# A change to a kernel

A Trainium2 kernel in raw Bass. Each change is traced through the code before it is run; then its result is given, and at the end why.

## The inputs

From the reference program:

~~~python
D_MODEL = 1024
BATCH = 1
SEQ = 256
DEPTH = 2
GRID_W = 64
CTX_LEN = 256
D_FF = 2816
CONV_WIDTH = 31
CONV_PAD = (CONV_WIDTH - 1) // 2
N_Q_HEADS = 16
N_KV_HEADS = 4
HEAD_DIM = 64
WINDOW = 128
BLOCK = 128
ROPE_BASE = 10000.0
NORM_EPS = 1e-6
N_MOD = 9
N_CONV_LAYERS = (DEPTH + 1) // 2
N_ATTN_LAYERS = DEPTH // 2
Q_DIM = N_Q_HEADS * HEAD_DIM
KV_DIM = N_KV_HEADS * HEAD_DIM
N_HEADS = D_MODEL // HEAD_DIM
MOBA_HEADS = N_HEADS // 2
DIL_HEADS = N_HEADS - MOBA_HEADS
MOBA_BLOCK = 256
MOBA_TOPK = 3
MOBA_QCHUNK = 16
DIL_PAIRS = ((128, 1), (512, 4), (2048, 16))
DIL_BLOCK = 128
NSA_HEADS = N_HEADS
NSA_GROUPS = 4
NSA_HPG = NSA_HEADS // NSA_GROUPS
NSA_CMP_LEN = 32
NSA_CMP_STRIDE = 16
NSA_CMP_HIDDEN = 2 * HEAD_DIM
NSA_SEL_BLOCK = 64
NSA_SEL_TOPN = 16
NSA_WINDOW = 512
NSA_WIN_BLOCK = 128
NSA_QCHUNK = 32
NSA_FORCE = 1.0e6
REL_BUCKETS = 32
REL_MAX_DIST = 2048
FFN_HIDDEN = -((-8 * D_MODEL) // (3 * 256)) * 256
PLE_DIM = 256
N_EVEN = (DEPTH + 1) // 2
def setup_inputs(seed=0):
    out = dict(first_inputs(seed))
    for name, value in second_inputs(seed + 1).items():
        if name != "x":
            out[name + "_2"] = value
    return out
def setup_inputs(seed=0):
    import zlib
    import numpy as np
    out = dict(_drawn_inputs(seed))
    spreads = {}
    factors = {'conv_pw1_b': 8.0,
     'conv_dw_b': 5.316,
     'conv_ln_b': 7.179,
     'conv_pw2_b': 4.038,
     'attn_sink': 8.0,
     'norm_mix_2': 8.0,
     'norm_ffn_2': 5.176,
     'norm_ple_2': 200.0,
     'qn_moba_2': 8.0,
     'kn_moba_2': 8.0,
     'qn_dil_2': 8.0,
     'kn_dil_2': 8.0,
     'qn_nsa_2': 8.0,
     'kn_cmp_2': 100.314,
     'kn_slc_2': 8.0,
     'kn_win_2': 8.0,
     'cmp_k_pos_2': 8.0,
     'cmp_k_b1_2': 64.0,
     'cmp_k_b2_2': 187.564,
     'cmp_v_pos_2': 24.371,
     'cmp_v_b1_2': 200.0,
     'cmp_v_b2_2': 64.0}
    for name, (base, spread) in spreads.items():
        noise = np.random.default_rng([zlib.crc32(name.encode()), seed]).standard_normal(out[name].shape)
        drawn = base * np.exp(spread * noise) if base else spread * noise
        out[name] = jnp.asarray(drawn.astype(out[name].dtype))
    for name, factor in factors.items():
        out[name] = (out[name] * factor).astype(out[name].dtype)
    return out
~~~

## The kernel

This version passes the check below. Parts that the changes do not touch are left out, as marked.

~~~python
from contextlib import ExitStack
import numpy as np
import concourse.bass as bass
from concourse import mybir
F32 = mybir.dt.float32
F32R = mybir.dt.float32r
ALU = mybir.AluOpType
ACT = mybir.ActivationFunctionType
AX = mybir.AxisListType
P = 128
D = 1024
DT = D // P
S = 256
HID = 2816
HT = HID // P
NH, HD, NKV = 16, 64, 4
SLAB_K, SLAB_N = 8, 256
SLAB = SLAB_K * SLAB_N
FIRST, SECOND = slice(0, SLAB // 2), slice(SLAB // 2, SLAB)
# ... lines 20 to 22 left out
EARLY, CHAIN = 2 * (CONV_W - 1), 5 * (CONV_W - 1)
BLOCK = 4
BLOCKS = -(-CONV_W // BLOCK)
# ... lines 26 to 31 stand in the diff
LOWEST = -3.0e38
def rel_bucket(dist):
    n = np.maximum(dist, 0)
    nf = np.maximum(n, 1).astype(np.float32)
    large = 16 + (np.log(nf / np.float32(16)) / np.float32(np.log(2048 / 16)) * 16).astype(np.int32)
# ... lines 37 to 50 left out
def rope_tables():
# ... lines 52 to 57 left out
    scale = HD ** -0.5
# ... lines 59 to 86 left out
VCOL = {}
_at = 0
for _name, _n in VECTORS:
    VCOL[_name] = _at
    _at += _n
NVEC = _at
NCONST = 4 * P + 2 * NCMP + 4
class Stage:
# ... lines 95 to 101 stand in the diff
    st = [Stage("start"), Stage("ada", 10)]
    both = 2 * S
    for layer in range(2):
        st += [Stage("mods", mod=0, layer=layer, gate=None if layer else False),
               Stage("norm", T=both, how="mod", mod=0)]
        st += ffn_stages(layer, both, ada=18 if layer else 22, mod=0)
        if layer == 0:
            st.insert(-1, Stage("mods", mod=0, layer=0, gate=True))
        st += [Stage("mods", mod=1, layer=layer),
               Stage("norm", T=both, how="mod", mod=1)]
        if layer == 1:
            st.insert(-1, Stage("mods", mod=2, layer=1))
        if layer == 0:
            st += [Stage("pw1", 8, T=both), Stage("conv"), Stage("pw2", 4, T=both, mod=1),
                   Stage("mods", mod=2, layer=0, gate=False),
                   Stage("norm", T=both, how="mod", mod=2),
                   Stage("up", 44, T=both, ada=22), Stage("mods", mod=2, layer=0, gate=True),
                   Stage("down", 12, T=both, mod=2)]
        else:
# ... lines 121 to 129 stand in the diff
            st += [Stage("qknorm", 6, gain=VCOL["qk_gain_nsa"]), Stage("nsakv", 5), Stage("cmp", 2),
                   Stage("att", what="nsa")]
        st += [Stage("wo", 4, T=S, mod=None),
               Stage("norm", T=S, how="gain", gain=VCOL["norm_ffn"] + DT * layer)]
        st += ffn_stages(layer, S)
        st.insert(-1, Stage("pleload", layer=layer))
        st += [Stage("pleproj", 1, layer=layer), Stage("norm", T=S, how="gain", gain=VCOL["norm_ple"] + DT * layer),
               Stage("plegate", 4, layer=layer)]
    st += [Stage("end")]
    for i, norm in enumerate(st):
# ... lines 140 to 147 left out
    made, before = 0, None
    for st in plan:
        st.made = made
        st.add0, st.up0, st.rs0 = at["add"], at["up"], at["rs"]
        st.n0, st.m0, st.g0, st.q0, st.qk0, st.att0 = at["n"], at["m"], at["g"], at["q"], at["qk"], at["att"]
        st.gp0, st.ple0 = at["gp"], at["ple"]
        st.u0, st.h0, st.sq0, st.sum0, st.std0 = at["u"], at["h"], at["sq"], at["sum"], at["std"]
# ... lines 155 to 184 left out
        if st.kind in ("down", "pw2", "wo", "ada"):
            at["sq"] += 4
            at["add"] += 4
        if st.kind in ("norm", "conv"):
# ... lines 189 to 192 left out
        if st.kind not in ("mods", "pleload", "pleproj"):
# ... lines 194 to 202 left out
class Steps:
    def __init__(self, eng, sem):
        self.eng, self.sem, self.n, self.dyn = eng, sem, 0, 0
    def done(self, ins):
        ins.then_inc(self.sem, 1)
        self.n += 1
        self.eng.wait_ge(self.sem, self.n + self.dyn)
# ... lines 210 to 222 left out
def build(nc, slabs_d, x_d, vec_d, const_d, w2_d, tab_d, hot_d, rope_d, mask_d, p_d, out_d, stop_after=None):
# ... lines 224 to 232 left out
    with ExitStack() as ctx:
        def sb(name, shape, dt=F32, where=ctx):
            return where.enter_context(nc.sbuf_tensor(name, shape, dt))
        def sem(name):
            return ctx.enter_context(nc.semaphore(name))
        x = sb("x", [P, DT, 2 * S])
        hhi = sb("hhi", [P, DT, 2 * S], F32R)
        hlo = sb("hlo", [P, DT, 2 * S], F32R)
# ... lines 241 to 244 left out
        vec = sb("vec", [P, NVEC])
        w2 = sb("w2", [P, 256])
        gate_sb = sb("gate_sb", [P, 2, 512])
        prod = sb("prod", [P, 2, 512])
        rs = sb("rs", [P, 2 * S])
# ... lines 250 to 255 left out
        eps = sb("eps", [P, 1])
        tab = sb("tab", [33, NH])
        gb = sb("gb", [P, DT, 2])
        junk = sb("junk", [P, 1])
# ... lines 260 to 265 stand in the diff
        with ExitStack() as first:
            hot = sb("hot", [33, 768], F32, first)
            lines = sb("line_rows", [NH, 768], F32, first)
# ... lines 269 to 311 left out
        ones = const[:, 2 * P:3 * P]
# ... lines 313 to 315 left out
        sq = gate_sb
        ub2 = ubuf[:, :, :, :].rearrange("p a s t -> p (a s) t")
        ub = prod[:, :, :].rearrange("p a (b c) -> p (a b) c", c=S)
        acc = ctx.enter_context(nc.psum_tensor("acc", [P, 2, 2, 512], F32))
        Mod = ctx.enter_context(nc.psum_tensor("Mod", [P, 512], F32))
        B = [Mod] + [ctx.enter_context(nc.psum_tensor(f"bank{i}", [P, 512], F32)) for i in (5, 6, 7)]
        sums = B[1]
# ... lines 323 to 335 left out
        eps_ready = sem("eps_ready")
        line_pe = sem("line_pe")
        c_ready = sem("c_ready")
        row_ready = sem("row_ready")
# ... lines 340 to 345 stand in the diff
        kd_act = sem("kd_act")
        sq_ready = sem("sq_ready")
        sq_added = sem("sq_added")
        sum_done = sem("sum_done")
        std_ready = sem("std_ready")
        rs_ready = sem("rs_ready")
        u_ready = sem("u_ready")
# ... lines 353 to 412 left out
        def raw_of(n, cols):
            return ada_raw[:, n - 2, cols] if 2 <= n < 2 + EXTRA else raw[:, n % 2, cols]
        def place(st, k):
            return (k // 2, k % 2) if st.items == 2 * DT else (k, 0)
        def conv_out(j):
            e = j - PE_TILES[0]
            return acc[:, e // 2, e % 2, :]
# ... lines 420 to 435 stand in the diff
            sp.dma_start(raw[:, 0, :], slabs_d[0]).then_inc(slab_landed[0], 16)
            sp.dma_start(raw[:, 1, :], slabs_d[1]).then_inc(slab_landed[1], 16)
# ... lines 438 to 457 left out
        @block.gpsimd
        def _(pool):
# ... lines 460 to 465 stand in the diff
            pool.sem_inc(s_free, 4)
            pool.sem_inc(pv_done, 2)
            pool.sem_inc(o_lo, 2)
            pool.sem_inc(pt_ready, 2)
            pool.sem_inc(t_ready, 4)
# ... lines 471 to 477 stand in the diff
            pool.dma_start(lines_d, lines[:, :]).then_inc(lines_done, 16)
            pool.wait_ge(lines_done, 16)
            def bias_rows(heads, kind):
                return bass.AP(skew_d.tensor, 384 * (2 * heads.start + kind) + 127,
                               [[2 * NH * 384 - 1, P], [768, len(heads)], [1, S]])
# ... lines 483 to 488 stand in the diff
                    nc.gpsimd.tensor_tensor(ub[:, k % 4, :], x[:, k, 0:S], rs[:, 0:S], ALU.mult).then_inc(u_pool, 1)
            go, skewed = 0, False
            for st in plan:
                if st.kind == "norm" and st.shared:
                    norm_share(st)
                if st.kind == "down" and not skewed:
                    skewed = True
                    pool.wait_ge(slab_used, st.n0)
                    pool.dma_start(skew_d, bass.AP(lines_d.tensor, 0, [[0, P], [1, NH * 768]])).then_inc(skew_done, 16)
# ... lines 498 to 502 left out
                if st.kind == "qknorm":
                    go += 1
                    pool.wait_ge(pool_go, go)
                    ab = st.slabs == 8
                    pool.wait_ge(skew_done, 16)
                    pool.dma_start(bt[:, 0:8, :], bias_rows(range(0, 8), 0)).then_inc(bias_landed, 16)
                    pool.dma_start(bt[:, 8:16, :], bias_rows(range(8, 16), 1 if ab else 0)).then_inc(bias_landed, 16)
# ... lines 510 to 519 left out
                if st.kind == "pleload":
                    if st.layer:
                        pool.wait_ge(p_split, 2 * st.layer)
                    pool.dma_start(ptok[:, :, :], p_d[st.layer]).then_inc(p_landed, 16)
        @block.scalar
        def _(act):
            step = Steps(act, act_step)
            act.dma_start(vec[:, :], vec_d).then_inc(vec_landed, 16)
            act.dma_start(const[:, :], const_d).then_inc(const_landed, 16)
            act.dma_start(w2[:, :], w2_d).then_inc(const_landed, 16)
            def hi(n, i=0, per=0, halves=(0, 1)):
# ... lines 531 to 536 left out
                for half in halves:
                    cols, used, ready = ((FIRST, half_used, hi_half), (SECOND, slab_used, hi_ready))[half]
                    if n >= 2:
                        act.wait_ge(used, n - 1 + i * per)
                    nc.scalar.activation(whi[:, n % 2, cols], raw_of(n, cols), ACT.Copy).then_inc(ready, 1)
            spares = iter(range(32))
            def preload(func):
                at = next(spares)
# ... lines 545 to 551 stand in the diff
                hi(0)
                hi(1)
            def ada_row(n, q, i, per):
# ... lines 555 to 558 left out
                nc.scalar.activation(arow[at:at + 4, q // 2 % 2 if per == 0 else 0, :], B[2 + q % 2][0:4, 0:SLAB_N], ACT.Copy).then_inc(row_ready, 1)
            def squares(st, first, last):
                for c in range(first, last):
                    if c >= 2:
                        act.wait_ge(sum_done, st.sum0 + c - 1)
# ... lines 564 to 571 stand in the diff
                        hi(st.n0 + 2 * p + c + 2)
                        if p == 4 and c == 0:
                            root(opening)
                        ada_row(st.n0 + 2 * p + c, st.q0 + 2 * p + c, 0, 0)
                    if p in (1, 2):
                        act.wait_ge(x_landed, 16)
                        for g in (2 * p - 2, 2 * p - 1):
                            act.wait_ge(sq_added, st.add0 + g + 1)
                            nc.scalar.activation(sq[:, :, :], x[:, 2 * g:2 * g + 2, :], ACT.Square)\
                                .then_inc(sq_ready, 1)
            def up_late(st):
                n, m = st.n0, st.m0
                with act.Fori(0, 11) as i:
# ... lines 585 to 591 left out
                    nc.scalar.activation(ghi[:, bass.ds(2 * i, 2), 0:S], prod[:, :, 0:S], ACT.Copy).then_inc(g_hi, 1)
            def up(st):
# ... lines 594 to 596 left out
                both = st.ada // 2
                act.wait_ge(lines_done, 16)
                for first, count, per in ((0, both, 4), (both, 11 - both, 2)):
# ... lines 600 to 603 left out
                    with act.Fori(0, count) as i:
# ... lines 605 to 620 left out
                        nc.scalar.activation(ghi[:, bass.ds(2 * first + 2 * i, 2), 0:st.T], prod[:, :, 0:st.T],
                                             ACT.Copy).then_inc(g_hi, 1)
            def residual(st):
                ks = st.slabs // 4
                def half(i):
                    for c in range(2):
                        for kk in range(ks):
                            if kk == ks - 1:
                                m = st.m0 + c
                                act.wait_ge(acc_free[m % 2], freed(m) + i)
                                if st.feeds:
                                    for t in range(2):
                                        g = st.feeds.gain + 2 * c + t
                                        nc.scalar.activation(hhi[:, bass.ds(2 * c + t + 4 * i, 1), 0:S],
# ... lines 635 to 650 stand in the diff
                    root(st)
                    if plan[plan.index(st) + 1].kind == "plegate":
                        preload(ACT.Sigmoid)
                    return
                x_final(act, st)
                if st is not opening:
# ... lines 657 to 664 stand in the diff
                    elif k % 2:
                        act.wait_ge(u_pool, st.up0 + k // 2 + 1)
                    else:
                        act.wait_ge(u_ready, st.u0 + k // 2 + 1)
                    c, s = (k // 2, k % 2) if st.items == 2 * DT else (k, 0)
                    dst = hhi[:, c, S * s:S * s + S]
                    if st.how == "mod":
# ... lines 672 to 679 stand in the diff
            def first_tap(j):
                w, b = VCOL["dw_w"] + CONV_W * j, VCOL["dw_b"] + j
                nc.scalar.activation(v[:, j, :].rearrange("p (s t) -> p s t", s=2), ub2[:, 2 * j:2 * j + 2, 0:S],
                                     ACT.Identity, bias=vec[:, b:b + 1], scale=vec[:, w:w + 1]).then_inc(tap0_ready, 1)
            def u_high(j):
                e = 2 * (j - PE_TILES[0])
                nc.scalar.activation(uhi[:, e:e + 2, :], ub2[:, 2 * j:2 * j + 2, :], ACT.Copy).then_inc(u_split, 1)
            def gated(st, i):
                act.wait_ge(acc_free[(st.m0 + 1) % 2], freed(st.m0 + 1) + i)
            def diagonals(b):
# ... lines 690 to 692 left out
                for t in range(BLOCK * b, min(BLOCK * b + BLOCK, CONV_W)):
                    for e in range(len(PE_TILES)):
                        at = CONV_W * e + t
                        nc.scalar.activation(diag_hi[:, t % (2 * BLOCK), e, :], ident, ACT.Copy,
                                             scale=tap_hi[:, at:at + 1].bitcast(F32))
                        ins = nc.scalar.activation(diag_lo[:, t % (2 * BLOCK), e, :], ident, ACT.Copy,
                                                   scale=tap_lo[:, at:at + 1])
                ins.then_inc(diag_ready, 1)
            def pw1(st):
# ... lines 702 to 704 left out
                for i in range(4):
# ... lines 706 to 714 left out
                    for t in range(2):
                        at = VCOL["pw1_b"] + DT + t + 2 * i
                        ins = nc.scalar.activation(gate_sb[:, t, :], acc[:, st.m0 % 2, t, :], ACT.Sigmoid,
                                                   bias=vec[:, at:at + 1])
# ... lines 719 to 723 left out
            def conv(st):
# ... lines 725 to 730 left out
                for j in PE_TILES:
                    ins = nc.scalar.activation(v[:, j, :], conv_out(j), ACT.Identity,
                                               bias=vec[:, VCOL["dw_b"] + j:VCOL["dw_b"] + j + 1])
                    if j != PE_TILES[0]:
                        ins.then_inc(acc_free[(j - PE_TILES[0]) // 2], 1)
                for c in range(DT):
                    act.wait_ge(d_ready, c + 1)
                    if c >= 2:
                        act.wait_ge(sum_done, st.sum0 + c - 1)
                    nc.scalar.activation(sq[:, c % 2, :], v[:, c, :], ACT.Square).then_inc(sq_ready, 1)
                preload(ACT.Sqrt)
                act.wait_ge(sum_done, st.sum0 + 8)
                nc.scalar.activation(rs[:, :], sums[:, :], ACT.Sqrt, bias=eps[:, 0:1], scale=1.0 / D)\
                    .then_inc(std_ready, 1)
                preload(ACT.Silu)
                for c in range(DT):
# ... lines 747 to 749 left out
                    step.done(nc.scalar.activation(sq[:, c % 2, :], v[:, c, :], ACT.Silu,
                                                   bias=vec[:, VCOL["ln_b"] + c:VCOL["ln_b"] + c + 1]))
                    nc.scalar.activation(hhi[:, c, :], sq[:, c % 2, :], ACT.Copy).then_inc(h_hi, 1)
# ... lines 753 to 765 left out
            def qknorm(st):
                n, m = st.n0, st.m0
                with act.Fori(0, st.slabs // 2) as i:
# ... lines 769 to 774 left out
                    for c in range(2):
                        act.wait_ge(sum_done, st.sum0 + c + 1 + 2 * i)
                        act.wait_ge(qk_done, st.qk0 + c + 1 + 2 * i)
                        nc.scalar.activation(prod[:, c, :], B[1 + c][:, :], ACT.Sqrt, bias=eps[:, 0:1],
                                             scale=1.0 / HD).then_inc(std_ready, 1)
# ... lines 780 to 798 left out
            def cmp_(st):
                for kv in range(2):
                    act.wait_ge(cmp_dve, kv + 1)
                    nc.scalar.activation(bhi[:, kv], blk[:, kv], ACT.Copy).then_inc(blk_hi, 1)
# ... lines 803 to 811 left out
                step.done(nc.scalar.activation(kf, B[1][:, 0:64], ACT.Identity,
                                               bias=vec[:, VCOL["cmp_k_b2"]:VCOL["cmp_k_b2"] + 1]))
                nc.scalar.activation(kcsq[:, :], kf, ACT.Square).then_inc(cmp_act, 1)
# ... lines 815 to 820 left out
                for g in range(NKV):
                    act.wait_ge(cmp_pe, 8 + g)
                    nc.scalar.activation(PcT[:, g, :, :], B[1 + g % 2][:, 0:256], ACT.Copy).then_inc(cmp_act, 1)
# ... lines 824 to 837 left out
            def att(st):
# ... lines 839 to 841 left out
                def exps(u):
# ... lines 843 to 845 left out
                    for s in range(2 if st.what == "nsa" else 1):
                        ins = nc.scalar.activation(sc[:, u % 4, keys * s:keys * (s + 1)],
                                                   sc[:, u % 4, keys * s:keys * (s + 1)], ACT.Exp,
                                                   bias=sp[:, 2 + s:3 + s], accum_out=sp[:, 4 + s:5 + s])
# ... lines 850 to 865 left out
                def out_hi(pair):
                    act.wait_ge(pv_done, 2 + A0 + 4 * pair + 4)
                    nc.scalar.activation(ohi[:, pair, :], acc[:, pair % 2, 0, 0:S], ACT.Copy).then_inc(o_hi, 1)
                ab = st.what == "ab"
# ... lines 870 to 884 left out
            def pleload(st):
                act.wait_ge(p_landed, 16 * (st.layer + 1))
                nc.scalar.activation(phi, ptok[:, :, :], ACT.Copy).then_inc(p_split, 1)
# ... lines 888 to 909 left out
        def _(dve):
            step = Steps(dve, dve_step)
            def lo(n, i=0, per=0, halves=(0, 1)):
                if n >= NS:
                    return
                for half in halves:
                    cols, ready, low = ((FIRST, hi_half, lo_half), (SECOND, hi_ready, lo_ready))[half]
                    dve.wait_ge(ready, n + 1 + i * per)
                    nc.vector.tensor_tensor(wlo[:, n % 2, cols], raw_of(n, cols),
                                            whi[:, n % 2, cols].bitcast(F32), ALU.subtract).then_inc(low, 1)
            def let_pool_load():
                nc.vector.memset(junk[:, :], 0.0).then_inc(pool_go, 1)
            def start(st):
# ... lines 923 to 927 left out
                step.done(nc.vector.memset(prod[:, :, :], 0.0))
                for j in range(2):
                    dve.wait_ge(line_pe, j + 1)
                    nc.vector.tensor_copy(lines[:, 384 * j:384 * j + 384], acc[0:NH, 0, j, 0:384])\
                        .then_inc(lines_ready, 1)
# ... lines 933 to 938 stand in the diff
            def ada(st):
                for n in range(2, 12):
                    lo(n)
                    if n in (5, 7):
                        for g in (n - 5, n - 4):
                            dve.wait_ge(sq_ready, st.sq0 + g + 1)
                            dve.wait_ge(sq_added, st.add0 + g + 1)
                            nc.vector.tensor_tensor(prod[:, :, :], prod[:, :, :], sq[:, :, :], ALU.add)\
# ... lines 947 to 952 left out
            def mods(st, rows=None):
# ... lines 954 to 969 left out
                if gate is not False:
                    sums_of(mG[:, st.mod], first + 2 * DT)
                    if st.mod != 1:
                        step.done(nc.vector.tensor_scalar(mG[:, st.mod], mG[:, st.mod], 0.5, None, ALU.mult))
            def norm(st):
                if st.late:
                    inverse(st)
                    return
                x_final(dve, st)
# ... lines 979 to 984 stand in the diff
                    c, s = place(st, k)
                    cols = slice(S * s, S * s + S)
                    dve.wait_ge(h_hi, st.h0 + k + 1)
                    if st.how == "mod":
                        ins = nc.vector.scalar_tensor_tensor(hlo[:, c, cols], ub[:, k % 4, :],
# ... lines 990 to 1006 stand in the diff
                    low(k)
                    if k + 3 < st.items and (k % 2 or not st.shared):
                        if k:
                            dve.wait_ge(h_ready, st.h0 + k)
                        scaled(k + 3)
            def up_late(st):
                n, m = st.n0, st.m0
                a, b = acc[:, m % 2, :, 0:S], acc[:, (m + 1) % 2, :, 0:S]
                scale = across(rs[:, 0:S], 2)
                dve.wait_ge(rs_ready, st.rs0)
                with dve.Fori(0, 11) as i:
                    lo(n + 2, i, 2, (0,))
                    dve.wait_ge(slab_used, n + 1 + 2 * i)
                    nc.vector.tensor_tensor(gate_sb[:, :, 0:S], a, scale, ALU.mult).then_inc(acc_free[m % 2], 1)
# ... lines 1021 to 1023 left out
                    nc.vector.tensor_tensor(prod[:, :, S:2 * S], b, scale, ALU.mult).then_inc(acc_free[(m + 1) % 2], 1)
# ... lines 1025 to 1034 left out
            def up(st):
# ... lines 1036 to 1038 left out
                both = st.ada // 2
                for first, count, per in ((0, both, 4), (both, 11 - both, 2)):
# ... lines 1041 to 1044 left out
                    T = st.T
                    with dve.Fori(0, count) as i:
# ... lines 1047 to 1052 left out
                        nc.vector.tensor_tensor(prod[:, :, 0:T], gate_sb[:, :, 0:T], acc[:, (m + 1) % 2, :, 0:T],
                                                ALU.mult).then_inc(acc_free[(m + 1) % 2], 1)
                        lo(n + per + 1, i, per, (1,))
                        dve.wait_ge(g_hi, st.g0 + first + 1 + i)
                        tiles = bass.ds(2 * first + 2 * i, 2)
                        nc.vector.tensor_tensor(glo[:, tiles, 0:T], prod[:, :, 0:T],
                                                ghi[:, tiles, 0:T].bitcast(F32), ALU.subtract).then_inc(g_lo, 1)
            def residual(st):
# ... lines 1061 to 1068 stand in the diff
                    for c in range(DT):
                        for s in range(2):
                            ins = nc.vector.tensor_scalar(x[:, c, S * s:S * s + S], x[:, c, S * s:S * s + S],
                                                          gb[:, c, s:s + 1], None, ALU.add)
                    step.done(ins)
                def half(i):
                    for c in range(2):
                        m = st.m0 + c
                        for kk in range(ks):
                            n = st.n0 + ks * c + kk
                            if kk == ks - 1:
# ... lines 1080 to 1093 left out
                                if st.feeds:
                                    for t in range(2):
                                        tile = bass.ds(2 * c + t + 4 * i, 1)
                                        g = st.feeds.gain + 2 * c + t
                                        dve.wait_ge(h_hi, st.h0 + 2 * c + t + 1 + 4 * i)
                                        nc.vector.scalar_tensor_tensor(
                                            hlo[:, tile, 0:S], x[:, tile, 0:S], vec[:, bass.ds(g + 4 * i, 1)],
                                            hhi[:, tile, 0:S].bitcast(F32), ALU.mult, ALU.subtract)\
# ... lines 1102 to 1111 stand in the diff
                    with dve.Fori(0, 2) as i:
                        half(i)
            def chain(first, last):
                for i in range(first, last):
                    late = i >= EARLY
                    tiles = DVE_LATE if late else DVE_EARLY
                    at = i - EARLY if late else i
                    j, t = tiles[at % len(tiles)], 1 + at // len(tiles)
                    w = VCOL["dw_w"] + CONV_W * j + t
# ... lines 1121 to 1125 left out
                    nc.vector.scalar_tensor_tensor(tile, ub2[:, 2 * j:2 * j + 2, t:t + S], vec[:, w:w + 1], tile,
                                                   ALU.mult, ALU.add).then_inc(conv_dve, 1)
# ... lines 1128 to 1158 left out
            def conv(st):
# ... lines 1160 to 1164 left out
                for c in range(DT):
                    nc.vector.tensor_tensor(v[:, c, :], v[:, c, :], rs[:, :], ALU.subtract).then_inc(d_ready, 1)
                dve.wait_ge(std_ready, st.std0 + 1)
                step.done(nc.vector.reciprocal(rs[:, :], rs[:, :]))
                def scaled(c):
                    g = VCOL["ln_g"] + c
                    nc.vector.scalar_tensor_tensor(v[:, c, :], v[:, c, :], vec[:, g:g + 1], rs[:, :],
                                                   ALU.mult, ALU.mult).then_inc(u_ready, 1)
# ... lines 1173 to 1180 left out
            def qkv(st):
# ... lines 1182 to 1185 left out
                for j in range(5):
# ... lines 1187 to 1190 left out
                    nc.vector.tensor_tensor(tmp, B[1 + j % 2][:, :].rearrange("p (a b) -> p a b", a=2),
                                            across(sin, 2), ALU.mult).then_inc(rope_done, 1)
# ... lines 1193 to 1195 left out
            def qknorm(st):
# ... lines 1197 to 1199 left out
                with dve.Fori(0, loops) as i:
# ... lines 1201 to 1203 left out
                    for c in range(2):
                        dve.wait_ge(std_ready, st.std0 + c + 1 + 2 * i)
# ... lines 1206 to 1215 left out
            def late_head_norm(c):
                st = [s for s in plan if s.kind == "qknorm" and s.slabs == 8][0]
                dve.wait_ge(std_ready, st.std0 + c + 7)
# ... lines 1219 to 1227 left out
            def cmp_(st):
# ... lines 1229 to 1231 left out
                for kv in range(2):
# ... lines 1233 to 1237 left out
                    dst = blk[:, kv].rearrange("p l (t c) -> p l t c", t=NKV)[:, :, :, 0:NCMP]
                    nc.vector.tensor_tensor(dst, src, pos, ALU.add).then_inc(cmp_dve, 1)
# ... lines 1240 to 1248 left out
                nc.vector.scalar_tensor_tensor(kf, kf, vec[:, VCOL["kn_cmp"]:VCOL["kn_cmp"] + 1], kcr[:, :],
                                               ALU.mult, ALU.mult).then_inc(cmp_dve, 1)
# ... lines 1251 to 1264 left out
                for q, ncol in ((0, 7), (1, NCMP)):
# ... lines 1266 to 1272 left out
                    nc.vector.tensor_tensor(pc, pc, across(cst[:, 2, :], ncol, 2), ALU.mult).then_inc(cmp_dve, 1)
            def att(st):
# ... lines 1275 to 1291 left out
                def biased(u):
# ... lines 1293 to 1297 left out
                    bias = mask[:, q, :] if win else bt[:, u // 2, P * (1 - q):S]
# ... lines 1299 to 1312 left out
                def normalised(u):
# ... lines 1314 to 1324 left out
                    for s in range(w):
                        p = sc[:, b, keys * s:keys * s + keys]
                        ins = nc.vector.tensor_scalar(p, p, sp[:, 7 + s:8 + s], None, ALU.mult)
# ... lines 1328 to 1332 left out
                for u in range(LEAD):
                    biased(u)
                for u in range(UNITS):
# ... lines 1336 to 1341 stand in the diff
                        lo(st.n0 + u // 8 + 2, halves=(u % 8 // 6,))
                    if u % 4 == 2 and u > 4:
                        out_lo(u // 4 - 1)
                out_lo(DT - 1)
            def pleload(st):
                dve.wait_ge(p_split, 2 * st.layer + 1)
# ... lines 1348 to 1371 left out
        def _(pe):
# ... lines 1373 to 1424 left out
            def ada_slab(n, q, i, per):
                slab_there(n, i, per)
                for k in range(SLAB_K):
# ... lines 1428 to 1430 left out
                    cols = slice(k * SLAB_N, (k + 1) * SLAB_N)
# ... lines 1432 to 1435 left out
            def ada_turn(q, i, half=0):
                pe.wait_ge(row_ready, q + 2 + 2 * i)
                pair = Mod[:, bass.ds(4 * q + 8 * i, 8)].rearrange("p (a t s) -> p a t s", a=2, t=2)
# ... lines 1439 to 1442 left out
            def square_sums(st, first, last):
                for c in range(first, last):
                    pe.wait_ge(sq_ready, st.sq0 + c + 1)
                    nc.tensor.matmul(sums[:, 0:st.T], ones, sq[:, c % 2, 0:st.T], start=(c == 0), stop=(c == DT - 1))\
# ... lines 1447 to 1452 stand in the diff
            def ada(st):
                for n in range(st.slabs):
                    if n >= 2:
# ... lines 1456 to 1465 left out
            def norm(st):
# ... lines 1467 to 1474 left out
            def half_pair(st, c, n, m, i, per):
                slab_there(n, i, per)
                set_free(m, i, 2)
                tiles_of(n, m, (hhi, hlo), st.T, i, per, paced=st if c == 0 else None).then_inc(slab_used, 1)
            def up_late(st):
# ... lines 1480 to 1482 left out
                tiles_of(n, m, (hhi, hlo), S, paced=st, mid=st.norm).then_inc(slab_used, 1)
                half_pair(st, 1, n + 1, m + 1, 0, 2)
                with pe.Fori(0, 10) as i:
                    for c in range(2):
                        slab_there(n + 2 + c, i, 2)
                        set_free(m + 2 + c, i, 2)
                        tiles_of(n + 2 + c, m + c, (hhi, hlo), S, i, 2).then_inc(slab_used, 1)
            def up(st):
# ... lines 1491 to 1493 left out
                both = st.ada // 2
# ... lines 1495 to 1531 left out
            def conv(st):
# ... lines 1533 to 1555 left out
                for c in range(DT):
                    pe.wait_ge(sq_ready, st.sq0 + c + 1)
                    nc.tensor.matmul(sums[:, :], ones, sq[:, c % 2, :], start=(c == 0), stop=(c == DT - 1))\
                        .then_inc(sum_done, 1)
            def qkv(st):
# ... lines 1561 to 1569 left out
                for j in range(5):
# ... lines 1571 to 1574 left out
                    nc.tensor.matmul(B[1 + j % 2][:, :], rot, t, start=True, stop=True).then_inc(rot_done, 1)
            def qknorm(st):
                n, m = st.n0, st.m0
                with pe.Fori(0, st.slabs // 2) as i:
                    for c in range(2):
                        slab_there(n + c, i, 2)
                        set_free(m + c, i, 2)
                        tiles_of(n + c, m + c, (hhi, hlo), S, i, 2, paced=None if c else st).then_inc(slab_used, 1)
                    for c in range(2):
                        pe.wait_ge(acc_free[(m + c) % 2], freed(m + c) + i)
                        nc.tensor.matmul(B[1 + c][:, :], headones, sq[:, c, :], start=True, stop=True)\
                            .then_inc(sum_done, 1)
# ... lines 1587 to 1593 left out
            def cmp_(st):
# ... lines 1595 to 1616 left out
                nc.tensor.matmul(B[2][:, 0:64], headones, kcsq[:, :], start=True, stop=True).then_inc(cmp_pe, 1)
# ... lines 1618 to 1636 left out
            def att(st):
# ... lines 1638 to 1647 left out
                ab = st.what == "ab"
# ... lines 1649 to 1775 left out
    for layer in range(2):
# ... lines 1777 to 1786 left out
    for layer in range(2):
# ... lines 1788 to 1826 left out
    return np.concatenate([parts[n] for n, _ in VECTORS], 1)
# ... lines 1828 to 1847 left out
~~~

## The check

Each version is built for the chip and then run in the instruction-level simulator with its race detector on. The run must end, and the outputs must be finite and agree with the reference within bounds. A version can fail by a data race, a semaphore race, a deadlock, NaN or inf, wrong values, a read of memory that it has not written, or a refusal by the build. The simulator fills memory that was never written with NaN and refuses most reads of bytes that still belong to an earlier tile.

## Change 1, to the kernel above

~~~diff
--- before.py
+++ after.py
@@ -26,6 +26,7 @@
 SP_ = S + 2 * PAD
 NCMP = (S - 32) // 16 + 1
 EPS = 1e-6
+ROOT_EPS = float(np.float32(EPS ** 0.5))
 MASKED = -1.0e30
 UNITS = 2 * NH
 LEAD = 3
@@ -95,7 +96,7 @@
     def __init__(self, kind, slabs=0, T=S, mod=None, layer=0, ada=0, gate=None, how=None, gain=None, what=None):
         self.kind, self.slabs, self.T, self.mod, self.layer = kind, slabs, T, mod, layer
         self.ada, self.gate, self.how, self.gain, self.what = ada, gate, how, gain, what
-        self.late, self.feeds, self.norm = False, None, None
+        self.late, self.feeds, self.norm, self.both = False, None, None, False
 def ffn_stages(layer, tokens, ada=0, mod=None):
     return [Stage("up", 22 + ada, T=tokens, ada=ada), Stage("down", 12, T=tokens, mod=mod)]
 def make_plan():
@@ -121,9 +122,10 @@
             st += [Stage("qkv", 6), Stage("att", what="window"), Stage("wo", 4, T=S, mod=1),
                    Stage("norm", T=S, how="mod", mod=2)]
             st += ffn_stages(1, S, mod=2)
-    st += [Stage("norm", T=S, how="final")]
+    st[-1].both = True
     for layer in range(2):
         st += [Stage("norm", T=S, how="gain", gain=VCOL["norm_mix"] + DT * layer)]
+        st[-1].both = layer == 0
         if layer == 0:
             st += [Stage("qknorm", 8, gain=VCOL["qk_gain_ab"]), Stage("att", 4, what="ab")]
         else:
@@ -260,6 +262,8 @@
         junk_act = sb("junk_act", [P, 1])
         spare = sb("spare", [P, 32])
         ptok = sb("ptok", [P, 2, S])
+        eps_sq = sb("eps_sq", [P, 1])
+        two_gains = sb("two_gains", [P, DT])
         with ExitStack() as ffn:
             ghi = sb("ghi", [P, HT, 2 * S], F32R, ffn)
             glo = sb("glo", [P, HT, 2 * S], F32R, ffn)
@@ -340,6 +344,8 @@
         row_turned = sem("row_turned")
         ple_gate = sem("ple_gate")
         ple_added = sem("ple_added")
+        x_summed = sem("x_summed")
+        x_root = sem("x_root")
         silu_done = sem("silu_done")
         g_prod = sem("g_prod")
         kd_dve = sem("kd_dve")
@@ -420,16 +426,16 @@
         v_bank = acc[:, 0, 1, :]
         def turn_bank(st, u):
             return acc[:, 1, 1, :] if st.what == "ab" else acc[:, u % 2, 1, :]
+        def gain_of(st, c):
+            return two_gains[:, c:c + 1] if st.both else vec[:, st.gain + c:st.gain + c + 1]
         def scaled_row(engine, st, k):
             c, s = place(st, k)
             cols = slice(S * s, S * s + S)
             if st.how == "mod":
                 g = mA[:, st.mod, c, s:s + 1]
-            elif st.how == "gain":
-                g = vec[:, st.gain + c:st.gain + c + 1]
             else:
-                g = vec[:, VCOL["final_g"] + c:VCOL["final_g"] + c + 1]
-            dst = x[:, c, cols] if st.how == "final" else ub[:, k % 4, :]
+                g = gain_of(st, c)
+            dst = ub[:, k % 4, :]
             return engine.scalar_tensor_tensor(dst, x[:, c, cols], g, rs[:, cols], ALU.mult, ALU.mult)
         @block.sync
         def _(sp):
@@ -460,6 +466,7 @@
             nc.gpsimd.memset(eps[:, :], EPS).then_inc(eps_ready, 1)
             nc.gpsimd.memset(tab[:, :], 1.0).then_inc(eps_ready, 1)
             nc.gpsimd.memset(arow[:, :, :], 0.0).then_inc(eps_ready, 1)
+            nc.gpsimd.memset(eps_sq[:, :], EPS * EPS).then_inc(eps_ready, 1)
             pool.sem_inc(acc_free[0], 1)
             pool.sem_inc(acc_free[1], 1)
             pool.sem_inc(qk_done, 2)
@@ -471,7 +478,7 @@
             pool.sem_inc(g_lo, 1)
             pool.sem_inc(g_prod, 1)
             pool.sem_inc(sq_added, 1)
-            pool.wait_ge(eps_ready, 3)
+            pool.wait_ge(eps_ready, 4)
             pool.dma_start(tab[0:32, :], tab_d).then_inc(loaded, 16)
             pool.dma_start(hot[:, :], hot_d).then_inc(loaded, 16)
             pool.wait_ge(lines_ready, 2)
@@ -483,6 +490,8 @@
             def norm_share(st):
                 x_final(pool, st)
                 pool.wait_ge(rs_ready, st.rs0 + 1)
+                if st.both:
+                    pool.wait_ge(x_summed, 1)
                 for k in range(1, st.items, 2):
                     if k >= 4:
                         pool.wait_ge(h_ready, st.h0 + k - 3)
@@ -545,7 +554,7 @@
                 nc.scalar.activation(spare[:, at:at + 1], eps[:, :], func)
             def start(st):
                 act.wait_ge(vec_landed, 16)
-                act.wait_ge(eps_ready, 3)
+                act.wait_ge(eps_ready, 4)
                 step.done(nc.scalar.activation(cs[:, :, 0], vec[:, VCOL["c"]:VCOL["c"] + DT], ACT.Silu))
                 step.done(nc.scalar.activation(cs[:, :, 1], vec[:, VCOL["c_ctx"]:VCOL["c_ctx"] + DT], ACT.Silu))
                 nc.scalar.activation(c4[:, :, 0:2], cs[:, :, :], ACT.Copy).then_inc(c_ready, 1)
@@ -564,8 +573,12 @@
                     nc.scalar.activation(sq[:, c % 2, 0:st.T], x[:, c, 0:st.T], ACT.Square).then_inc(sq_ready, 1)
             def root(st):
                 act.wait_ge(sum_done, st.sum0 + (1 if st.summed else DT))
-                nc.scalar.activation(rs[:, 0:st.T], sums[:, 0:st.T], ACT.Sqrt, bias=eps[:, 0:1], scale=1.0 / D)\
-                    .then_inc(std_ready, 1)
+                nc.scalar.activation(rs[:, 0:st.T], sums[:, 0:st.T], ACT.Sqrt,
+                                     bias=(eps_sq if st.both else eps)[:, 0:1], scale=1.0 / D).then_inc(std_ready, 1)
+                if st.both:
+                    act.wait_ge(x_summed, 1)
+                    nc.scalar.activation(rs[:, S:2 * S], B[2][:, 0:S], ACT.Sqrt, bias=eps[:, 0:1],
+                                         scale=1.0 / (D * ROOT_EPS * ROOT_EPS)).then_inc(x_root, 1)
             def ada(st):
                 for p in range(st.slabs // 2):
                     for c in range(2):
@@ -635,16 +648,21 @@
                                                              x[:, bass.ds(2 * c + t + 4 * i, 1), 0:S], ACT.Copy,
                                                              scale=vec[:, bass.ds(g + 4 * i, 1)]).then_inc(h_hi, 1)
                                 act.wait_ge(sq_added, st.add0 + c + 1 + 2 * i)
-                                nc.scalar.activation(sq[:, :, 0:st.T], x[:, bass.ds(2 * c + 4 * i, 2), 0:st.T],
-                                                     ACT.Square).then_inc(sq_ready, 1)
+                                ins = nc.scalar.activation(sq[:, :, 0:st.T], x[:, bass.ds(2 * c + 4 * i, 2), 0:st.T],
+                                                           ACT.Square, scale=ROOT_EPS if st.both else 1.0)
+                                for t in range(2) if st.both else ():
+                                    g = VCOL["final_g"] + 2 * c + t + 4 * i
+                                    ins = nc.scalar.activation(sq[:, t, S:2 * S], x[:, 2 * c + t + 4 * i, 0:S],
+                                                               ACT.Square, scale=vec[:, g:g + 1])
+                                ins.then_inc(sq_ready, 1)
                             hi(st.n0 + 2 + ks * c + kk, i, 2 * ks)
-                if st.feeds:
+                if st.feeds or st.both:
                     half(0)
                     half(1)
                 else:
                     with act.Fori(0, 2) as i:
                         half(i)
-                if st.feeds:
+                if st.feeds or st.both:
                     preload(ACT.Sqrt)
             def norm(st):
                 if st.late:
@@ -657,8 +675,6 @@
                     if not st.summed:
                         squares(st, 0, DT)
                     root(st)
-                if st.how == "final":
-                    return
                 for k in range(st.items):
                     if not st.shared:
                         act.wait_ge(u_ready, st.u0 + k + 1)
@@ -672,8 +688,7 @@
                         ins = nc.scalar.activation(dst, ub[:, k % 4, :], ACT.Identity,
                                                    bias=mB[:, st.mod, c, s:s + 1])
                     elif k % 2:
-                        ins = nc.scalar.activation(dst, ub[:, k % 4, :], ACT.Copy,
-                                                   scale=vec[:, st.gain + c:st.gain + c + 1])
+                        ins = nc.scalar.activation(dst, ub[:, k % 4, :], ACT.Copy, scale=gain_of(st, c))
                     else:
                         ins = nc.scalar.activation(dst, ub[:, k % 4, :], ACT.Copy)
                     ins.then_inc(h_hi, 1)
@@ -933,6 +948,8 @@
                 dve.wait_ge(vec_landed, 16)
                 for col in (VCOL["qk_gain_ab"], VCOL["qk_gain_nsa"]):
                     nc.vector.tensor_scalar(vec[:, col:col + 4], vec[:, col:col + 4], HD ** -0.5, None, ALU.mult)
+                f, g = VCOL["final_g"], VCOL["norm_mix"]
+                step.done(nc.vector.tensor_tensor(two_gains[:, :], vec[:, f:f + DT], vec[:, g:g + DT], ALU.mult))
             def inverse(st):
                 dve.wait_ge(std_ready, st.std0 + 1)
                 nc.vector.reciprocal(rs[:, 0:st.T], rs[:, 0:st.T]).then_inc(rs_ready, 1)
@@ -979,6 +996,8 @@
                 if st is not opening:
                     inverse(st)
                 dve.wait_ge(rs_ready, st.rs0 + 1)
+                if st.both:
+                    dve.wait_ge(x_summed, 1)
                 def scaled(k):
                     scaled_row(nc.vector, st, k).then_inc(u_ready, 1)
                 def low(k):
@@ -990,17 +1009,12 @@
                                                              mB[:, st.mod, c, s:s + 1],
                                                              hhi[:, c, cols].bitcast(F32), ALU.add, ALU.subtract)
                     elif k % 2:
-                        g = st.gain + c
-                        ins = nc.vector.scalar_tensor_tensor(hlo[:, c, cols], ub[:, k % 4, :], vec[:, g:g + 1],
+                        ins = nc.vector.scalar_tensor_tensor(hlo[:, c, cols], ub[:, k % 4, :], gain_of(st, c),
                                                              hhi[:, c, cols].bitcast(F32), ALU.mult, ALU.subtract)
                     else:
                         ins = nc.vector.tensor_tensor(hlo[:, c, cols], ub[:, k % 4, :],
                                                       hhi[:, c, cols].bitcast(F32), ALU.subtract)
                     ins.then_inc(h_ready, 1)
-                if st.how == "final":
-                    for k in range(st.items):
-                        scaled(k)
-                    return
                 for k in (0, 2) if st.shared else (0, 1, 2):
                     scaled(k)
                 for k in range(st.items):
@@ -1061,8 +1075,9 @@
                 ks = st.slabs // 4
                 xf = x[:, :, :].rearrange("p a b -> p (a b)")
                 mGf = mG[:, :, :, :].rearrange("p a b c -> p (a b c)")
+                wide = 2 * S if st.both else st.T
                 dve.wait_ge(g_lo, st.g0 + 1)
-                step.done(nc.vector.memset(prod[:, :, 0:st.T], 0.0))
+                step.done(nc.vector.memset(prod[:, :, 0:wide], 0.0))
                 if st.kind == "pw2":
                     b2 = VCOL["pw2_b"]
                     step.done(nc.vector.tensor_tensor(gb[:, :, :], mG[:, 1], across(vec[:, b2:b2 + DT], 2, 2), ALU.mult))
@@ -1102,10 +1117,10 @@
                                             .then_inc(h_ready, 1)
                                 dve.wait_ge(sq_ready, st.sq0 + c + 1 + 2 * i)
                                 dve.wait_ge(sq_added, st.add0 + c + 1 + 2 * i)
-                                nc.vector.tensor_tensor(prod[:, :, 0:st.T], prod[:, :, 0:st.T], sq[:, :, 0:st.T],
+                                nc.vector.tensor_tensor(prod[:, :, 0:wide], prod[:, :, 0:wide], sq[:, :, 0:wide],
                                                         ALU.add).then_inc(sq_added, 1)
                             lo(n + 2, i, 2 * ks)
-                if st.feeds:
+                if st.feeds or st.both:
                     half(0)
                     half(1)
                 else:
@@ -1336,6 +1351,13 @@
                     normalised(u)
                     if u + LEAD < UNITS:
                         biased(u + LEAD)
+                    if st.what == "ab" and u == 6:
+                        dve.wait_ge(x_root, 1)
+                        step.done(nc.vector.reciprocal(rs[:, S:2 * S], rs[:, S:2 * S]))
+                    if st.what == "ab" and 8 <= u < 16:
+                        c, g = u - 8, VCOL["final_g"] + u - 8
+                        step.done(nc.vector.scalar_tensor_tensor(x[:, c, 0:S], x[:, c, 0:S], vec[:, g:g + 1],
+                                                                 rs[:, S:2 * S], ALU.mult, ALU.mult))
                     if st.what == "ab" and u in (1, 4):
                         late_head_norm(u // 4)
                     if st.what == "ab" and u % 8 in (3, 6):
@@ -1447,6 +1469,17 @@
                         .then_inc(sum_done, 1)
             def added_sums(st):
                 pe.wait_ge(sq_added, st.add0 + 1)
+                if st.both:
+                    for c in range(2):
+                        nc.tensor.matmul(sums[:, 0:S], ones, prod[:, c, S:2 * S], start=(c == 0), stop=False)
+                    for c in range(2):
+                        ins = nc.tensor.matmul(sums[:, 0:S], ones, prod[:, c, 0:S], start=False,
+                                               stop=(c == 1))
+                    ins.then_inc(sum_done, 1)
+                    for c in range(2):
+                        ins = nc.tensor.matmul(B[2][:, 0:S], ones, prod[:, c, 0:S], start=(c == 0), stop=(c == 1))
+                    ins.then_inc(x_summed, 1)
+                    return
                 for c in range(2):
                     ins = nc.tensor.matmul(sums[:, 0:st.T], ones, prod[:, c, 0:st.T], start=(c == 0), stop=(c == 1))
                 ins.then_inc(sum_done, 1)
~~~

### Trace

1. The hunks, in order.
- `ROOT_EPS`: a host constant, 1e-3.
- `Stage.both`: a new flag, False by default.
- `make_plan`: the `how="final"` norm is gone; the layer-1 `down` and the first `norm_mix` norm get `both`.
- New SBUF: `eps_sq` [P,1] and `two_gains` [P,8]. New semaphores: `x_summed`, `x_root`.
- `gain_of` and `scaled_row`: the gain comes from `two_gains` if `both`; `dst` is always `ub`.
- Pool: a fourth memset, `eps_ready` waits raised to 4, and an `x_summed` wait in `norm_share`.
- ACT: `root` gains a second Sqrt into `rs[:, S:2*S]`; `residual` writes two kinds of squares and is unrolled.
- DVE: the `two_gains` product, a `wide` memset and add, an `x_summed` wait, and in `att` a reciprocal and eight writes of `x`.
- PE: `added_sums` makes six matmuls into `B[1]` and `B[2]`.

2. Does the algebra hold? Let M1 = mean(x²) and M2 = mean(f²x²). The old path made y = x·f/sqrt(M1+e), then y·g/sqrt(mean(y²)+e). Since mean(y²) = M2/(M1+e), the result is x·f·g/sqrt(M2 + e·M1 + e²). The new `sums` holds `prod[:, c, S:2*S]` (f²x²) plus `prod[:, c, 0:S]` (e·x², from `scale=ROOT_EPS` inside Square). With `scale=1.0 / D` and bias `EPS * EPS` that is exactly the radicand. `B[2]` holds the sum of e·x²; scaled by 1/(D·ROOT_EPS²) with bias `eps` it gives sqrt(M1+e). The reciprocal times x times f is y, as `att` writes it. All magnitudes are normal fp32. The formula is equal.

3. Which stage gets the first flag? After layer 1 of the first stack the last append is `st += ffn_stages(1, S, mod=2)`, whose last entry is `down`, so `st[-1].both` marks it, with T = 256. The norm's flag is set before `qknorm` is appended and only for layer 0. Both sides of the pair are right.

4. Squares, by count. For c, i in {0,1}², ACT waits `sq_added >= add0+c+1+2i`, writes `sq[:, :, 0:256]`, then for t = 0, 1 writes `sq[:, t, 256:512]` with `scale=vec[:, g:g+1]`, g = final_g + 2c + t + 4i (0 to 7). Only the last ACTIVATE increments `sq_ready`, so four per stage, matching `at["sq"] += 4`. The Trainium skill states that ScalarE's queue is strict FIFO, so the increment stands after the earlier writes. DVE waits `sq_ready >= sq0+c+1+2i` and adds 512 columns of each half. Trip c=0,i=0 waits add0+1, which includes Pool's preset; the last, c=1,i=1, waits add0+4. No square is overwritten before its add.

5. Can the wider half of `prod` or `sq` still be in use? The wide memset follows `dve.wait_ge(g_lo, st.g0 + 1)`, the same gate that guards 0:S. In `up_late`, `prod[:, :, S:2 * S]` precedes the product that feeds `ghi` and `glo`, so the last `g_lo` lies after it; in `up` with T = S the printed lines use 0:T only. The `down` with T = 512 already sums over all of `prod`, so `wide` is a supported extent. Indices with i as a plain int serve `x[:, 2 * c + t + 4 * i, 0:S]`, because `both` unrolls `half` on ACT and DVE.

6. PE sums. The norm's `add0` is past four adds, so `add0+1` counts the preset and all of them. Group one: start at c=0 of S:2S, three more with `start=False`, stop on the last; one bank, one open group. Then `B[2]`, its own start. `sum_done` is raised once. Is `prod` overwritten while the `B[2]` matmuls still read it? `ub` is `prod`: slots 0 and 2 are DVE's, slots 1 and 3 Pool's. DVE and Pool both wait `x_summed >= 1` before their first `ub` write. Closed.

7. Bank 6 afterwards. ACT reads `B[2]` after `x_summed`. The next PE write printed is `nc.tensor.matmul(B[1 + c][:, :], headones, ...)` in `qknorm`. ACT's `x_root` Sqrt stands before its `h_hi` copies in FIFO order; DVE waits `h_hi`, raises `h_ready`, and `tiles_of(..., paced=st)` is paced on the norm's output before these matmuls; the `sq` they consume is itself from ACT later still. The root Sqrt reads bank 5 while PE writes bank 6: different banks, no collision. Closed so far as `tiles_of` is printed.

8. Counters. `root` raises `std_ready` once; the second Sqrt uses `x_root`, so `late_head_norm`'s `std0 + c + 7` is unaffected. Removing the final norm removes its `scaled(k)` increments of `u_ready` together with its stage, and the offsets are derived from the plan. Whether `summed`, `shared` and `x_final` follow for a norm whose predecessor is now `down` is decided in lines left out (140 to 147, 155 to 184, 189 to 192, 353 to 412). If `summed` were False, `x_summed` would never rise and ACT, DVE and Pool would hang. The removed norm stood right after the same `down`, and `added_sums` exists for such norms; nothing printed contradicts it.

9. New names. `eps_sq` is written by Pool before ACT's `wait_ge(eps_ready, 4)`; the four increments come from one Pool stream. `two_gains` is written in DVE `start` after `vec_landed` with `step.done`, many stages before `gain_of` reads it; ACT's read follows `u_pool`/`u_ready` dependencies reaching back through DVE. All operands are SBUF [P,1] scalars or PSUM inputs of ACT. One PSUM input only. The new tensors hold 36 bytes a partition.

10. The delayed rewrite of `x`. At u=6 DVE waits `x_root >= 1`, already raised by ACT before `qknorm`, and takes the reciprocal of `rs[:, S:2*S]` with `step.done`. At u=8 it rewrites `x[:, 0, 0:S]`, at u=12 tile 4, at u=15 tile 7: each once, eight tiles. Does Pool still read odd tiles of `x` for the norm? Each Pool product raises `u_pool`; ACT waits it, copies and raises `h_hi`; DVE's `low(k)` waits `h_hi` for every k before leaving the norm. ACT's squares of `x` ended before `sq_ready`. So the writes follow all readers. `wo` adds to `x` on DVE after `att`, with the last rewrite awaited.

11. Could `rs[:, S:2*S]` be changed between the norm and u=6? The printed `inverse` touches `rs[:, 0:st.T]` with T = 256; `qknorm` puts its roots in `prod`. Lines 1206 to 1215 and 1219 to 1227 are left out, so a scratch use there is not visible.

12. Weighing. Arithmetic, counts and orderings close on printed lines. The riskiest access is the late write of `x` against Pool's reads, closed by `dve.wait_ge(h_hi, st.h0 + k + 1)`; next is `ub` over `prod`, closed by the `x_summed` waits. The residue is the unprinted derivation of `summed`, which would fail as a hang, and of `x_final`. The forecast is a pass.

Verdict before the run: it passes the check (chance of passing: 82 in 100).

### Result

The version passed the check. It also gave the right result on a Trainium2 chip.

## Why change 1 passed

A near version failed with a data race:

~~~text
RaceCondition: Single-core race (core 0)
WRITE(prod) without proper synchronization with prior op READ(prod) which is PE instruction #9271, but this WRITE is only synchronized with PE instructions through #9270.
Prior Instruction I-10694 :  PE Matmult out=[dt.float32@bank6_set:[[512, 128], [1, 256]]] in=[dt.float32@prod_set:[[1024, 128], [1, 256]], dt.float32@const_set+256:[[546, 128], [1, 128]]] start_tensor_calc=True stop_tensor_calc=False tile_size=(128, 128) tile_position=(0, 0) 
[cut]
~~~

From that version to this one:

~~~diff
--- before.py
+++ after.py
@@ -491,4 +491,6 @@
                 x_final(pool, st)
                 pool.wait_ge(rs_ready, st.rs0 + 1)
+                if st.both:
+                    pool.wait_ge(x_summed, 1)
                 for k in range(1, st.items, 2):
                     if k >= 4:
@@ -995,4 +997,6 @@
                     inverse(st)
                 dve.wait_ge(rs_ready, st.rs0 + 1)
+                if st.both:
+                    dve.wait_ge(x_summed, 1)
                 def scaled(k):
                     scaled_row(nc.vector, st, k).then_inc(u_ready, 1)
~~~

The risky place is the reuse of `prod`. The norm's `ub` is a view of `prod`: slots 0 and 2 are `prod[:, 0, 0:S]` and `prod[:, 1, 0:S]`, which `added_sums` now reads twice. The first group into `sums` ends in `sum_done`. The second, into `B[2]`, ends later in `x_summed`.

`std_ready`, then `rs_ready`, follow from `sum_done` alone, because ACT signals `std_ready` before its own `x_summed` wait. Without a further wait, `scaled(0)` may overwrite slot 0 while the `B[2]` matmul still reads it.

The near version's message fits. The read is a PE matmul into bank6 with start true and stop false, so c = 0 of the `B[2]` group, and the write is ordered only through PE #9270, one matmul earlier. The message does not name the writer; it is likely DVE's `scaled(0)`.

In this version `dve.wait_ge(x_summed, 1)` stands before every `ub` write by DVE in the `both` norm. With `shared`, Pool's odd k go to slots 1 and 3, the S:2S halves, which only the first group reads; the evidence ties the fault to DVE's wait.

The rule comes from the code and the message; the Trainium skill's architecture overview agrees that engines synchronize only through semaphores. The near version on a chip: not run.

The trace in hindsight. The forecast was right. Step 6 decided it: `ub` lies over `prod`, and `x_summed` holds off the first `ub` write until the `B[2]` matmuls end. That is exactly the near version's race.

Step 9 is false in "All operands are SBUF [P,1] scalars or PSUM inputs of ACT": the `two_gains` product takes [P,8] SBUF tensors, and the `x` rewrite takes 256-column tensors. Both are legal on VectorE.

Steps 5, 7, 8 and 11 leaned on left-out lines. The pass settles, for the simulator, step 8's doubt that `x_summed` might never rise and step 11's doubt about scratch use of `rs[:, S:2*S]`; the chip's right result is a separate confirmation.

To carry over. To carry over, when a second matmul group that reads a shared buffer is added after the one whose semaphore releases it, check that each writer reusing bytes that the second group reads is ordered after the last group's matmuls (here by a wait for its increment), not only by a chain that starts at the first.
